# A change to a kernel

A Trainium2 kernel in raw Bass. Each change is traced through the code before it is run; then its result is given, and at the end why.

## The inputs

From the reference program:

~~~python
D_MODEL = 1024
BATCH = 1
SEQ = 1024
DEPTH = 2
GRID_W = 64
CTX_LEN = 256
HEAD_DIM = 64
N_EVEN = (DEPTH + 1) // 2
N_ODD = DEPTH // 2
NA_HEADS = 8
NA_WIN_H_MAX = 8
NA_WIN_W = 16
NA_WIDTH = NA_HEADS * HEAD_DIM
GLA_HEADS = 4
GLA_DK = 64
GLA_DV = 128
GLA_KW = GLA_HEADS * GLA_DK
GLA_VW = GLA_HEADS * GLA_DV
GLA_GATE_RANK = 16
GLA_TAU = 16.0
GLA_CHUNK = 64
AB_SIZES = (NA_WIDTH, NA_WIDTH, NA_WIDTH, GLA_KW, GLA_KW, GLA_VW, GLA_VW, GLA_GATE_RANK, GLA_GATE_RANK)
IN_AB = 3 * NA_WIDTH + 2 * GLA_KW + 2 * GLA_VW + 2 * GLA_GATE_RANK
SWA_HEADS = 16
SWA_KV_HEADS = 4
SWA_GROUP = SWA_HEADS // SWA_KV_HEADS
SWA_WINDOW = 128
SWA_BLOCK = 128
IN_C = (SWA_HEADS + 2 * SWA_KV_HEADS) * HEAD_DIM
D_FF = 2816
CONV_W = 3
ROPE_BASE = 10000.0
ROPE_AXIS_DIM = HEAD_DIM // 2
EPS = 1e-6
NEG_INF = -1e30
kernel_name = 'hybrid_na_gla_swa_prefix_dit_trunk'
_drawn_inputs = setup_inputs
def setup_inputs(seed: int = 0) -> dict:
    key = jax.random.key(seed)
    ks = iter(jax.random.split(key, 32))
    f32 = jnp.float32
    D = D_MODEL
    def w(shape, fan_in, s=1.0):
        return jax.random.normal(next(ks), shape, f32) * (s * fan_in ** -0.5)
    def gain(shape):
        return 1.0 + 0.1 * jax.random.normal(next(ks), shape, f32)
    def small(shape, s=0.02):
        return s * jax.random.normal(next(ks), shape, f32)
    return {
        'x': jax.random.normal(next(ks), (BATCH, SEQ, D), f32),
        'c': jax.random.normal(next(ks), (BATCH, D), f32),
        'ctx': jax.random.normal(next(ks), (BATCH, CTX_LEN, D), f32),
        'c_ctx': jax.random.normal(next(ks), (D,), f32),
        'w_mod': w((DEPTH, D, 6 * D), D, 0.5),
        'b_mod': small((DEPTH, 6 * D)),
        'g_mix_pre': gain((DEPTH, D)),
        'g_mix_post': gain((DEPTH, D)),
        'g_ffn_pre': gain((DEPTH, D)),
        'g_ffn_post': gain((DEPTH, D)),
        'w_out': w((DEPTH, D, D), D),
        'w_up': w((DEPTH, D, 2 * D_FF), D),
        'conv_w': w((DEPTH, CONV_W, 2 * D_FF), CONV_W),
        'conv_b': small((DEPTH, 2 * D_FF)),
        'w_down': w((DEPTH, D_FF, D), D_FF),
        'w_in_ab': w((N_EVEN, D, IN_AB), D),
        'na_rpb': small((N_EVEN, NA_HEADS, 2 * NA_WIN_H_MAX - 1, 2 * NA_WIN_W - 1), 0.1),
        'gla_wa2': w((N_EVEN, 2, GLA_GATE_RANK, GLA_KW), GLA_GATE_RANK),
        'gla_ba': small((N_EVEN, 2, GLA_KW), 0.1),
        'gla_g': gain((N_EVEN, GLA_VW)),
        'w_in_c': w((N_ODD, D, IN_C), D),
        'swa_sink': jax.random.normal(next(ks), (N_ODD, SWA_HEADS), f32),
    }
def setup_inputs(seed=0):
    import zlib
    import numpy as np
    out = dict(_drawn_inputs(seed))
    spreads = {}
    factors = {'conv_b': 5.324, 'na_rpb': 8.0, 'gla_ba': 4.537, 'swa_sink': 8.0}
    for name, (base, spread) in spreads.items():
        noise = np.random.default_rng([zlib.crc32(name.encode()), seed]).standard_normal(out[name].shape)
        drawn = base * np.exp(spread * noise) if base else spread * noise
        out[name] = jnp.asarray(drawn.astype(out[name].dtype))
    for name, factor in factors.items():
        out[name] = (out[name] * factor).astype(out[name].dtype)
    return out
~~~

## The kernel

This version passes the check below. Parts that the changes do not touch are left out, as marked.

~~~python
from contextlib import ExitStack
import concourse.bass as bass
from concourse import mybir
from concourse.alu_op_type import AluOpType as ALU
ACT = mybir.ActivationFunctionType
AX_X = mybir.AxisListType.X
F32 = mybir.dt.float32
F32R = mybir.dt.float32r
ds = bass.ds
P = 128
D = 1024
KD = D // P
LAT, CTXN = 1024, 256
TOK = LAT + CTXN
LAT_TILES, CTX_TILES = LAT // P, CTXN // P
GRID_W = 64
HEAD = 64
DEPTH = 2
NA_HEADS, NA_ROWS, NA_WIN = 8, 8, 16
NAW = NA_HEADS * HEAD
# ... lines 21 to 23 left out
SWA_HEADS, KV, GROUP = 16, 4, 4
IN_C = (SWA_HEADS + 2 * KV) * HEAD
DFF = 2816
FT = DFF // P
# ... lines 28 to 30 left out
SCALE = HEAD ** -0.5
# ... lines 32 to 47 left out
EDGE_SLOTS, INNER_SLOTS = 15, 9
BIAS_COLS = (EDGE_SLOTS + INNER_SLOTS) * GRID_W
class Net:
    def __init__(self, ins, scratch):
        self.x, self.c, self.ctx, self.c_ctx, self.w_mod, self.b_mod = (
            ins[n] for n in ("x", "c", "ctx", "c_ctx", "w_mod", "b_mod"))
        self.g_mix_pre, self.g_mix_post, self.g_ffn_pre, self.g_ffn_post, self.w_out, self.w_up = (
            ins[n] for n in ("g_mix_pre", "g_mix_post", "g_ffn_pre", "g_ffn_post", "w_out", "w_up"))
        self.conv_w, self.conv_b, self.w_down, self.w_in_ab, self.na_rpb, self.gla_wa2 = (
            ins[n] for n in ("conv_w", "conv_b", "w_down", "w_in_ab", "na_rpb", "gla_wa2"))
        self.gla_ba, self.gla_g, self.w_in_c, self.swa_sink, self.const_d, self.rope_d = (
# ... lines 59 to 66 stand in the diff
    return lambda name, shape: ctx.enter_context(nc.psum_tensor(name, shape, F32))
def sems(nc, net, ctx, stage):
    net.last_stage, net.this_stage = net.this_stage, []
    def make(name):
        s = ctx.enter_context(nc.semaphore(f"{stage}_{name}"))
        net.this_stage.append(s.num)
# ... lines 73 to 84 left out
def param_runs(net):
# ... lines 86 to 97 left out
    for name, count in PARAM_ROWS:
        done = 0
        while done < count:
            at = PCOL[name] + done
            n = min(count - done, P - at % P)
# ... lines 103 to 115 stand in the diff
        BR = NA_HEADS * EDGE_SLOTS
        pad = sb("rpb_pad", [BR, P])
        slid = sb("rpb_slid", [GRID_W, BR, GRID_W])
        table = sb("rpb_table", [P, BR, GRID_W])
        never = sb("never", [P, NA_HEADS, GRID_W])
        ps_b = [pb(f"ps_b{r}", [P, 512]) for r in range(2)]
        pad_set, b_mm, b_done = sem("pad_set"), sem("b_mm"), sem("b_done")
# ... lines 123 to 129 stand in the diff
        with nc.Block() as block:
            @block.sync
            def _(sp):
                sp.dma_start(net.const[:], net.const_d).then_inc(const_in, 16)
                for tile, part, n, src in runs:
# ... lines 135 to 147 stand in the diff
                    n = min(P, N_PCOL - i * P)
                    t = pe.transpose(ps_cols[:, i, 0:n], rows[0:n, i, :], net.ident[0:n, 0:n])
# ... lines 150 to 163 stand in the diff
                        flat = slid[:].rearrange("p r c -> p (r c)")
                        for n in range(B_STEPS):
                            if n >= 2:
# ... lines 167 to 172 stand in the diff
                pool.memset(net.half[:], -0.5).then_inc(half_set, 1)
                pool.memset(never[:], 8 * NEG).then_inc(half_set, 1)
                pool.memset(pad[:], 0.0).then_inc(pad_set, 1)
                pool.wait_ge(pad_set, 1)
                width = 2 * NA_WIN - 1
                at = GRID_W - NA_WIN
                pool.dma_start(pad[:, at:at + width], net.na_rpb[0].rearrange("h r c -> (h r) c")).then_inc(pad_in, 16)
                pool.wait_ge(pad_in, 16)
                pool.dma_start(net.rpb_rows_d[0:BR, :], pad[:]).then_inc(pad_out, 16)
# ... lines 182 to 189 left out
                dst = net.bias_d.rearrange("h p n -> p h n")
# ... lines 191 to 201 left out
            def _(act):
                act.wait_ge(cols_done, 1)
                act.activation(cond[:], param(net, "c", 0, 2 * KD).rearrange("p (s k) -> p k s", s=2), ACT.Silu).then_inc(cond_done, 1)
            @block.vector
            def _(dve):
                dve.sem_inc(chunk_out, 2)
# ... lines 208 to 219 stand in the diff
                        for n in range(B_STEPS):
                            dst = table[:, 8 * n:8 * n + 8, :]
                            dve.wait_ge(b_mm, n + 1)
                            dve.scalar_tensor_tensor(dst, ps_b[n % 2][:].rearrange("p (r c) -> p r c", r=8), 1.0 / SCALE, ok,
# ... lines 224 to 232 stand in the diff
                        part = [mod[:, layer, (3 * site + n) * KD:(3 * site + n + 1) * KD, :] for n in range(3)]
                        gain = [param(net, g, layer * KD, KD).unsqueeze(2).to_broadcast([P, KD, 2]) for g in (pre, post)]
                        dve.tensor_copy(net.shift[:, layer, site], part[0]).then_inc(derived, 1)
                        dve.scalar_tensor_tensor(net.scale[:, layer, site], part[1], 1.0, gain[0], ALU.add, ALU.mult).then_inc(derived, 1)
                        dve.tensor_tensor(net.gate[:, layer, site], part[2], gain[1], ALU.mult).then_inc(derived, 1)
                    taps = param(net, "conv_w", layer * 3 * 2 * FT, 3 * 2 * FT).rearrange("p (t f) -> p f t", t=3)
                    dve.tensor_copy(net.conv[:, layer, :, 0:3], taps).then_inc(derived, 1)
                    dve.tensor_copy(net.conv[:, layer, :, 3], param(net, "conv_b", layer * 2 * FT, 2 * FT)).then_inc(derived, 1)
                dve.wait_ge(derived, 1 + DEPTH * 8)
def project_stage(nc, net, name, layer, site, tiles, weights, out_T, kind, pairs, tail=None):
    NT = len(tiles)
    T = NT * P
# ... lines 245 to 251 left out
    with ExitStack() as ctx:
        sb, pb, sem = sbuf(nc, ctx), psum(nc, ctx), sems(nc, net, ctx, name)
# ... lines 254 to 264 left out
        x_in = [sem(f"x_in{g}") for g in range(len(segs))]
        w_in = [sem(f"w_in{s}") for s in range(2)]
        sq, ms, rstd, hn, tr, mod1, h_ready = (sem(n) for n in ("sq", "ms", "rstd", "hn", "tr", "mod1", "h_ready"))
        whi, wlo, mm, conv1, act_gate, dve_step, out_ready, taps = (sem(n) for n in (
            "whi", "wlo", "mm", "conv1", "act_gate", "dve_step", "out_ready", "taps"))
        evac = [sem(f"evac{r}") for r in range(2)]
        stored = [sem(f"stored{n}") for n in range(2 if kind == "ffn" else 4)]
        STEPS = 4 * len(streams) + 1
# ... lines 273 to 277 left out
        with nc.Block() as block:
            @block.sync
            def _(sp):
                def load(i, s):
                    for a, b, src in cols(i, s):
                        sp.dma_start(raw[s][:, :, a:b], w_view[:, :, src]).then_inc(w_in[s], 16)
                def store(i, s):
                    if kind == "ffn":
                        sp.wait_ge(out_ready, i * 2 + s + 1)
                        sp.dma_start(out_T[ds(i * (2 * P) + s * P, P), 0:T], buf[4 + s]).then_inc(stored[s], 16)
                    else:
                        for r in range(2):
                            sp.wait_ge(evac[r], i * 2 + (s + 2))
                            sp.dma_start(out_T[ds(i * (4 * P) + (2 * s + r) * P, P), 0:T], buf[2 * s + r]).then_inc(stored[2 * s + r], 16)
                for done in stored:
                    sp.sem_inc(done, 16)
# ... lines 294 to 303 left out
                if tail:
                    sp.wait_ge(wlo, 2 * bodies - 1)
                    sp.dma_start(raw[0][:, :, 0:P], w_view[:, :, tail[0]:tail[0] + P]).then_inc(w_in[0], 16)
                for s in range(2):
                    store(bodies - 1, s)
                if tail:
                    sp.wait_ge(evac[0], 1 + pairs + 1)
                    rows = tail[0] + P - tail[1]
                    sp.dma_start(out_T[tail[1]:tail[1] + rows, 0:T], buf[0][P - rows:P, :]).then_inc(stored[0], 16)
                for n, done in enumerate(stored):
                    sp.wait_ge(done, 16 * (1 + bodies + (bool(tail) and n == 0)))
            @block.scalar
            def _(act):
# ... lines 317 to 327 left out
                for u, (g, c) in enumerate(units):
# ... lines 329 to 333 left out
                    act.activation(hf[u % 2][:, 0:b - a], ps_t[u % 2][:, 0:b - a], ACT.Identity,
                                   scale=net.scale[:, layer, site, c, stream:stream + 1],
                                   bias=net.shift[:, layer, site, c, stream:stream + 1]).then_inc(mod1, 1)
# ... lines 337 to 340 left out
                def evacuate(i, s):
                    if kind == "ffn":
                        act.wait_ge(taps, i * 2 + s + 1)
                        act.wait_ge(dve_step, i * (2 * STEPS) + ((s + 1) * STEPS))
                        for r in range(2):
                            act.wait_ge(mm, i * 4 + (2 * s + r + 5))
                            act.activation(buf[2 * s + r], ps[r][:, 0:T], ACT.Identity, scale=tap[s][:, r, 1:2],
                                           bias=tap[s][:, r, 3:4]).then_inc(conv1, 1)
# ... lines 349 to 379 left out
            def _(dve):
# ... lines 381 to 401 left out
                def evacuate(i, s):
                    if kind == "ffn":
                        base = 2 * STEPS + s * STEPS
                        step = 0
                        for r in range(2):
                            dve.wait_ge(conv1, i * 4 + (2 * s + r + 1))
                            for tapn, shift in ((0, -1), (2, 1)):
                                for lo, hi, _ in streams:
                                    dst = buf[2 * s + r][:, max(lo - shift, lo):min(hi - shift, hi)]
                                    src = ps[r][:, max(lo + shift, lo):min(hi + shift, hi)]
                                    last = tapn == 2 and hi == T
# ... lines 413 to 481 left out
def close_stage(nc, net, name, layer, site, src_T, weights, width, x_tiles, out_tiles):
# ... lines 483 to 488 left out
    with ExitStack() as ctx:
        sb, pb, sem = sbuf(nc, ctx), psum(nc, ctx), sems(nc, net, ctx, name)
# ... lines 491 to 507 left out
        base = net.tiles_stored * 16 // 2
# ... lines 509 to 521 left out
        with nc.Block() as block:
# ... lines 523 to 537 left out
            def _(pool):
# ... lines 539 to 548 left out
                for s in range(2):
                    pool.wait_ge(stored[s], base + 16 * (NT // 2))
# ... lines 551 to 569 left out
            def _(dve):
                dve.sem_inc(lo, 4)
# ... lines 572 to 579 left out
                for g, (t0, t1) in enumerate(groups):
# ... lines 581 to 589 left out
                    for t in range(t0, t1):
                        dve.wait_ge(sq, t + 1)
                        dve.tensor_scalar(stat[:, 1, t:t + 1], stat[:, 0, t:t + 1], 1.0 / D, EPS, ALU.mult, ALU.add).then_inc(ms, 1)
                        dve.wait_ge(rstd, t + 1)
                        if t >= 2:
                            dve.wait_ge(stored[t % 2], base + 16 * (t // 2))
                        dve.scalar_tensor_tensor(yt[:, t % 2, :], ps[t - t0][:], stat[:, 2, t:t + 1], gate[:, int(t >= LAT_TILES), :],
                                                 ALU.mult, ALU.mult).then_inc(scaled, 1)
                        dve.wait_ge(scaled, t + 1)
                        dve.wait_ge(x_in, 16 * t1)
                        dve.tensor_tensor(yt[:, t % 2, :], yt[:, t % 2, :], xt[:, t - t0, :], ALU.add).then_inc(added, 1)
            @block.tensor
            def _(pe):
                pe.sem_inc(mm, 2)
                for s in range(streams):
# ... lines 605 to 609 left out
                    pe.wait_ge(diag_used, (s + 1) * KD)
                    pe.sem_inc(gate_mm, 1)
                pe.wait_ge(gate_set, streams)
                for g, (t0, t1) in enumerate(groups):
                    def multiply(J, b, s, first, last):
# ... lines 615 to 626 left out
                        if last:
                            pe.wait_ge(y_done, t1)
                            pe.sem_inc(mm, 1)
# ... lines 630 to 632 left out
def attention_stage(nc, net, name, proj, y_T, banded):
    GROUPS = KV if banded else NA_HEADS // 2
    BODIES = GROUPS // 2
    CHUNKS = 2 if banded else 1
    T_OUT = LAT if banded else TOK
    HALF = P // 2
# ... lines 639 to 645 stand in the diff
        yb = [sb(f"{name}_yb{n}", [P, CHUNKS * P]) for n in range(2)]
        prob = [sb(f"{name}_prob{n}", [P, 832]) for n in range(2)]
        pt = [sb(f"{name}_pt{n}", [P, 7 * P]) for n in range(2)]
        mx = sb(f"{name}_mx", [P, 3, 2])
        den = sb(f"{name}_den", [P, 4, 3])
        if banded:
            q_sw = [sb(f"{name}_q_sw{r}", [P, CHUNKS, LAT]) for r in range(2)]
            k_sw = [sb(f"{name}_k_sw{r}", [P, LAT]) for r in range(2)]
            rope = sb(f"{name}_rope", [P, 2, LAT])
            sink_all = sb(f"{name}_sink_all", [P, SWA_HEADS])
            sink8 = [sb(f"{name}_sink8{r}", [P, GROUP]) for r in range(2)]
        else:
            bias = [sb(f"{name}_bias{r}", [P, 2, BIAS_COLS]) for r in range(2)]
        ps_s = [pb(f"{name}_ps_s{n}", [P, 1024]) for n in range(2)]
        ps_p = pb(f"{name}_ps_p", [P, 1024])
        ps_o = pb(f"{name}_ps_o", [P, 512])
# ... lines 662 to 679 stand in the diff
                lat = (max(tile - 1, 0) * P, min(tile + 2, LAT_TILES) * P)
                c0 = CCOL["swa_mask"] + (P if tile == 0 else 0)
                u["bias"] = net.const[:, c0:c0 + lat[1] - lat[0]]
            else:
                first, second = (min(max(row - NA_ROWS // 2, 0), LAT // GRID_W - NA_ROWS) for row in (2 * tile, 2 * tile + 1))
# ... lines 685 to 688 left out
                u["bias"] = bias[r][:, head, slot * GRID_W:(slot + n) * GRID_W]
            keys, blocks = [], []
            at = 0
            for a, b in (lat, (LAT, TOK)):
# ... lines 693 to 703 stand in the diff
        tiles = range(T_OUT // P)
        units = [unit(r, tile, head) for r in range(2) for tile in tiles for head in range(heads)]
        U = len(units)
# ... lines 707 to 709 left out
        front_of = [0]
        for w in units:
            front_of.append(front_of[-1] + (2 if w["bias"] is not None else 1))
# ... lines 713 to 719 stand in the diff
            @block.sync
            def _(sp):
                def load(i, r):
                    g = i * 2 + r
                    inc = lambda d: d.then_inc(ld[r], 16)
                    if banded:
                        qr = proj[ds(i * (2 * GROUP * HEAD) + r * GROUP * HEAD, GROUP * HEAD), :]
                        kr = proj[ds(i * (2 * HEAD) + (SWA_HEADS + r) * HEAD, HEAD), :]
                        vr = proj[ds(i * (2 * HEAD) + (SWA_HEADS + KV + r) * HEAD, HEAD), :]
                        swap = qr.rearrange("(c h two) t -> two h c t", c=2, two=2)
                        kswap = kr.rearrange("(h two) t -> two h t", two=2)
                        inc(sp.dma_start(q[r][:], qr.rearrange("(c p) t -> p c t", c=2)[:, :, 0:LAT]))
# ... lines 732 to 743 stand in the diff
                    sp.wait_ge(y_ev, i * Y + ((r + 1) * YG + 1))
                    rows = y_T[ds(i * (2 * CHUNKS * P) + r * CHUNKS * P, CHUNKS * P), 0:T_OUT]
                    sp.dma_start(rows.rearrange("(c p) t -> p c t", c=CHUNKS), yt[r][:]).then_inc(stored[r], 16)
                for r in range(2):
                    sp.sem_inc(stored[r], 16)
                if banded:
                    sp.dma_start(rope[:], net.rope_d.rearrange("n p t -> p n t")).then_inc(rope_in, 16)
                    sp.dma_start(sink_all[:], net.swa_sink[0:1, :].to_broadcast([P, SWA_HEADS])).then_inc(rope_in, 16)
# ... lines 752 to 758 left out
                    store(BODIES - 1, r)
                for r in range(2):
                    sp.wait_ge(stored[r], 16 * (1 + BODIES))
# ... lines 762 to 790 stand in the diff
                    for n, (a, b) in enumerate(V_GROUPS):
                        if n:
                            pe.wait_ge(v_ev, i * (2 * len(V_GROUPS)) + (r * len(V_GROUPS) + n))
                        pe.sem_inc(turning, 1)
                        for t in range(a, b):
                            rows = HEAD if banded else P
                            m = pe.transpose(ps_y[:, (t - a) * VW_:(t - a + 1) * VW_], vt[r][0:rows, t * P:(t + 1) * P],
                                             net.ident[0:rows, 0:rows])
                        m.then_inc(v_tr, 1)
                    pe.wait_ge(v_ev, i * (2 * len(V_GROUPS)) + ((r + 1) * len(V_GROUPS)))
# ... lines 801 to 807 stand in the diff
                    m.then_inc(scores, 1)
                def transpose(i, u):
                    w = units[u]
                    pe.wait_ge(pt_a, i * U + (u + 1))
                    pe.wait_ge(pt_b, i * U + (u + 1))
                    pe.wait_ge(probs, i * U + (u + 3))
                    for j, (at, n, _) in enumerate(w["blocks"]):
                        m = pe.transpose(ps_p[0:n, j * P:(j + 1) * P], prob[u % 2][:, at:at + n], net.ident)
                    m.then_inc(trans, 1)
                def output(i, u):
                    w = units[u]
                    pe.wait_ge(normed, i * U + (u + 1))
                    pe.wait_ge(pt_a, i * U + (u + 2))
# ... lines 821 to 827 stand in the diff
                    pe.wait_ge(normed, i * U + (heads * (y + 1) + 1))
                    for c in range(CHUNKS):
                        m = pe.transpose(ps_y[:, c * P:(c + 1) * P], yb[y % 2][:, c * P:(c + 1) * P], net.ident)
                    m.then_inc(y_tr, 1)
                with pe.Fori(0, BODIES) as i:
# ... lines 833 to 846 left out
            def _(act):
                act.sem_inc(probs, 2)
                act.sem_inc(pt_b, 1)
                act.sem_inc(y_ev, 1)
# ... lines 851 to 855 left out
                def exponentials(i, u):
# ... lines 857 to 859 left out
                    if banded:
                        act.activation(den[:, u % 4, 1:2], sink8[w["r"]][:, w["head"]:w["head"] + 1], ACT.Exp,
                                       bias=mx[:, 2, u % 2:u % 2 + 1], scale=SCALE).then_inc(sinks, 1)
                    act.activation(prob[u % 2][:, 0:w["n"]], ps_s[u % 2][:, 0:w["n"]], ACT.Exp, bias=mx[:, 2, u % 2:u % 2 + 1],
                                   scale=SCALE, accum_out=den[:, u % 4, 0:1]).then_inc(probs, 1)
                def copy_b(i, u):
# ... lines 866 to 868 left out
                    if n > 4:
                        act.activation(pt[u % 2][:, 4 * P:n * P], ps_p[:, 4 * P:n * P], ACT.Copy).then_inc(pt_b, 1)
                    else:
                        act.sem_inc(pt_b, 1)
# ... lines 873 to 889 left out
            @block.vector
            def _(dve):
                dve.sem_inc(pt_a, 1)
# ... lines 893 to 898 stand in the diff
                def maximum(i, u):
                    w = units[u]
                    s, lat, n = ps_s[u % 2], w["lat"], w["n"]
# ... lines 902 to 905 left out
                    if w["bias"] is not None:
                        dve.sem_inc(held, 1)
                        dve.tensor_tensor_reduce(s[:, 0:lat], s[:, 0:lat], w["bias"], 1.0, row[0], ALU.add, ALU.max, row[1])\
# ... lines 909 to 916 left out
                    else:
                        dve.tensor_scalar(row[2], top, -SCALE, None, ALU.mult).then_inc(maxed, 1)
                def copy_a(i, u):
# ... lines 920 to 922 left out
                    dve.tensor_copy(pt[u % 2][:, 0:n * P], ps_p[:, 0:n * P]).then_inc(pt_a, 1)
                R = 2 if banded else 1
                def normalise(i, u):
# ... lines 926 to 928 left out
                    if banded:
                        dve.tensor_tensor(d[0], d[0], d[1], ALU.add).then_inc(recip, 1)
                        dve.wait_ge(recip, i * (R * U) + (R * u + 1))
                    dve.reciprocal(d[2], d[0]).then_inc(recip, 1)
# ... lines 933 to 939 stand in the diff
                        if banded and u % UG == 0 and u < U:
                            r = u // UG
                            dve.tensor_scalar(sink8[r][:], sink_all[:, ds(i * (2 * GROUP) + r * GROUP, GROUP)], 1.0, None,
                                              ALU.mult).then_inc(zeroed, 1)
# ... lines 944 to 950 left out
def gla_stage(nc, net, name, proj, y_T):
# ... lines 952 to 959 left out
    with ExitStack() as ctx:
        sb, pb, sem = sbuf(nc, ctx), psum(nc, ctx), sems(nc, net, ctx, name)
# ... lines 962 to 983 left out
        ps_o = [pb(f"{name}_ps_o", [P, 512])[:], bank_z[:, 0:512]]
        ps_t = [bank_z[:, 512:1024], bank_z[:, 1024:1536]]
        (z_in, qk_in, v_in, r_in, masks, z_mm, z_abs, z_exp, z_ln, z_min, la_done, silu, gated, v_tr, v_ev, scanned, e1, e2,
         e3, diff, qt_done, kt_done, kd_done, decs, kd_tr, kd_ev, att_mm, att_s, ds_mm, st, st_pe, o_mm, o_ev, o_sum, sq, ms,
         rstd, normed, y_tr, y_ev, stored) = (sem(n) for n in (
# ... lines 989 to 997 left out
        with nc.Block() as block:
            @block.sync
            def _(sp):
                rows = lambda base, n: proj[base:base + n, :]
                for d in range(2):
                    sp.dma_start(zt[d][:], rows(base_z + d * RANK, RANK)).then_inc(z_in, 16)
                sp.dma_start(wa[:], net.gla_wa2[0].rearrange("d k n -> k d n")).then_inc(z_in, 16)
                sp.dma_start(vf[:], rows(base_v, VW).rearrange("(h p) t -> p h t", p=P)).then_inc(v_in, 16)
                sp.dma_start(qf[:], rows(base_q, KW).rearrange("(h p) t -> p h t", p=P)).then_inc(qk_in, 16)
                sp.dma_start(kf[:], rows(base_k, KW).rearrange("(h p) t -> p h t", p=P)).then_inc(qk_in, 16)
                sp.dma_start(sr[:], rows(base_r, VW).rearrange("(h p) t -> p h t", p=P)).then_inc(r_in, 16)
# ... lines 1009 to 1011 left out
                sp.dma_start(out[:, :, cut * P:TOK], sr[:, :, cut * P:TOK]).then_inc(stored, 16)
# ... lines 1013 to 1016 left out
            def _(pool):
# ... lines 1018 to 1026 left out
                for n, t in enumerate(order[1]):
                    pool.wait_ge(ms, n + 1)
                    pool.tensor_tensor(stat[:, 2, t, :], stat[:, 1, t, :], net.half[:, 0:GLA_HEADS], ALU.pow).then_inc(rstd, 1)
            @block.tensor
            def _(pe):
# ... lines 1032 to 1071 left out
                def increments(N, d, t):
                    for x, half in enumerate(halves[d]):
# ... lines 1074 to 1076 left out
                        rows = hp_rows[half]
# ... lines 1078 to 1176 left out
            def _(dve):
# ... lines 1178 to 1186 left out
                for h in range(GLA_HEADS):
                    dve.tensor_scalar(sr[:, h, :], sr[:, h, :], param(net, "gla_g", h, 1), None, ALU.mult).then_inc(gated, 1)
# ... lines 1189 to 1192 left out
                for d in range(2):
# ... lines 1194 to 1209 left out
                    dve.scalar_tensor_tensor(qt[:], qf[:], DK ** -0.5, e[:], ALU.mult, ALU.mult).then_inc(qt_done, 1)
                    dve.wait_ge(e3, d + 1)
                    dve.tensor_tensor(kd, kd, kf[:], ALU.mult).then_inc(kd_done, 1)
                    dve.wait_ge(e2, d + 1)
                    dve.tensor_tensor(kt, kf[:], e[:], ALU.mult).then_inc(kt_done, 1)
                    dve.wait_ge(decs, d + 1)
                    def mask(N):
# ... lines 1217 to 1219 left out
                        for hp in range(2):
                            dve.tensor_tensor(att[N % 2][:, hp], ps_a[hp][:, 0:PAIRS * P].rearrange("p (c q) -> p c q", c=PAIRS),
                                              tri[d], ALU.mult).then_inc(att_s, 1)
                    def finish(n):
                        t = order[1][n]
                        dve.wait_ge(sq, GLA_HEADS * (n + 1))
                        dve.tensor_scalar(stat[:, 1, t, :], stat[:, 0, t, :], 1.0 / DV, EPS, ALU.mult, ALU.add).then_inc(ms, 1)
# ... lines 1227 to 1239 left out
                    for n, t in enumerate(order[d]):
# ... lines 1241 to 1260 left out
                        if d:
                            dve.wait_ge(o_mm, N + 1)
                            dve.tensor_tensor(o[:, t, :], ps_o[N % 2], o[:, t, :], ALU.add).then_inc(o_sum, 1)
# ... lines 1264 to 1268 left out
                    if d:
                        gate(NT - 3)
                        finish(NT - 1)
                        gate(NT - 2)
# ... lines 1273 to 1279 stand in the diff
    with ExitStack() as ctx:
        sb = sbuf(nc, ctx)
        net.const = sb("const", [P, N_CONST])
        net.pcol = sb("pcol", [P, N_PCOL])
        net.shift, net.scale, net.gate = (sb(n, [P, DEPTH, 2, KD, 2]) for n in ("shift", "scale", "gate"))
        net.conv = sb("conv", [P, DEPTH, 2 * FT, 4])
        net.half = sb("half", [P, 4])
        net.tile_stored = [ctx.enter_context(nc.semaphore(f"tile_stored{n}")) for n in range(2)]
        net.tiles_stored = 0
        net.pad_in, net.pad_out, net.slid_in, net.b_stored = (
            ctx.enter_context(nc.semaphore(n)) for n in ("pad_in", "pad_out", "slid_in", "b_stored"))
        net.ident = net.const[:, CCOL["ident"]:CCOL["ident"] + P]
        tiles = lambda ap, n: [ap[t * P:(t + 1) * P, :] for t in range(n)]
        x0 = tiles(net.x[0], LAT_TILES) + tiles(net.ctx[0], CTX_TILES)
        x1, x2 = tiles(net.x1_d, LAT_TILES + CTX_TILES), tiles(net.x2_d, LAT_TILES + CTX_TILES)
        x3, x4 = tiles(net.x3_d, LAT_TILES), tiles(out[0], LAT_TILES)
        setup_stage(nc, net)
        project_stage(nc, net, "in0", 0, 0, x0, net.w_in_ab[0], net.proj0_d, "plain", (IN_AB - 2 * RANK) // (2 * P),
                      tail=(IN_AB - P, IN_AB - 2 * RANK))
        attention_stage(nc, net, "na", net.proj0_d, net.y0_d, False)
        gla_stage(nc, net, "gla", net.proj0_d, net.y0_d)
        close_stage(nc, net, "out0", 0, 0, net.y0_d, net.w_out[0], D, x0, x1)
        project_stage(nc, net, "up0", 0, 1, x1, net.w_up[0], net.hid0_d, "ffn", FT)
        close_stage(nc, net, "down0", 0, 1, net.hid0_d, net.w_down[0], DFF, x1, x2)
        project_stage(nc, net, "in1", 1, 0, x2, net.w_in_c[0], net.proj1_d, "plain", IN_C // (2 * P))
        attention_stage(nc, net, "swa", net.proj1_d, net.y1_d, True)
        close_stage(nc, net, "out1", 1, 0, net.y1_d, net.w_out[1], D, x2[:LAT_TILES], x3)
        project_stage(nc, net, "up1", 1, 1, x3, net.w_up[1], net.hid1_d, "ffn", FT)
        close_stage(nc, net, "down1", 1, 1, net.hid1_d, net.w_down[1], DFF, x3, x4)
_INS = ["x", "c", "ctx", "c_ctx", "w_mod", "b_mod", "g_mix_pre", "g_mix_post", "g_ffn_pre", "g_ffn_post", "w_out", "w_up",
        "conv_w", "conv_b", "w_down", "w_in_ab", "na_rpb", "gla_wa2", "gla_ba", "gla_g", "w_in_c", "swa_sink"]
def constants():
    import numpy as np
    i, j = np.arange(P)[:, None], np.arange(P)[None, :]
    cq, ck = np.arange(P)[:, None] % GRID_W, np.arange(GRID_W)[None, :]
    start = np.clip(cq - NA_WIN // 2, 0, GRID_W - NA_WIN)
    ok = (ck >= start) & (ck < start + NA_WIN)
    same = (i // CHUNK) == (j // CHUNK)
    key = np.arange(3 * P)[None, :] - P
    parts = {
# ... lines 1320 to 1329 left out
    cos, sin = np.cos(ang).T, np.sin(ang).T
    pair = (np.arange(P) % HEAD) // 2
    sign = np.where(np.arange(P) % 2 == 0, -1.0, 1.0)[:, None]
    rope = np.stack([cos[pair], sin[pair] * sign]).astype(np.float32)
    return const, rope
def kernel(**inputs):
    import numpy as np
    import concourse.bacc as bacc
    from concourse.bass_utils import run_bass_kernel_spmd
    nc = bacc.Bacc("TRN2", target_bir_lowering=False, num_devices=1)
    const, rope = constants()
    arrays = {f"in_{n}": np.ascontiguousarray(inputs[n]) for n in _INS}
    arrays["in_const_d"], arrays["in_rope_d"] = const, rope
    ins = {n[3:]: nc.dram_tensor(n, a.shape, mybir.dt.from_np(a.dtype), kind="ExternalInput").ap() for n, a in arrays.items()}
    scratch = {n: nc.dram_tensor(f"scratch_{n}", shape, F32, kind="Internal").ap() for n, shape in SCRATCH.items()}
    out = nc.dram_tensor("out_0", (1, LAT, D), F32, kind="ExternalOutput").ap()
    trunk(nc, ins, out, scratch)
    r = run_bass_kernel_spmd(nc, [arrays], core_ids=[0])
    return r.results[0]["out_0"]
~~~

## The check

Each version is built for the chip and then run in the instruction-level simulator with its race detector on. The run must end, and the outputs must be finite and agree with the reference within bounds. A version can fail by a data race, a semaphore race, a deadlock, NaN or inf, wrong values, a read of memory that it has not written, or a refusal by the build. The simulator fills memory that was never written with NaN and refuses most reads of bytes that still belong to an earlier tile.

## Change 1, to the kernel above

~~~diff
--- before.py
+++ after.py
@@ -59,8 +59,8 @@
             ins[n] for n in ("gla_ba", "gla_g", "w_in_c", "swa_sink", "const_d", "rope_d"))
         self.proj0_d, self.y0_d, self.x1_d, self.hid0_d, self.x2_d, self.proj1_d = (
             scratch[n] for n in ("proj0", "y0", "x1", "hid0", "x2", "proj1"))
-        self.y1_d, self.x3_d, self.hid1_d, self.bias_d, self.rpb_rows_d = (
-            scratch[n] for n in ("y1", "x3", "hid1", "bias", "rpb_rows"))
+        self.y1_d, self.x3_d, self.hid1_d, self.bias_d, self.rpb_rows_d, self.mod_d = (
+            scratch[n] for n in ("y1", "x3", "hid1", "bias", "rpb_rows", "mod"))
 def sbuf(nc, ctx):
     return lambda name, shape, dt=F32: ctx.enter_context(nc.sbuf_tensor(name, shape, dt))
 def psum(nc, ctx):
@@ -103,13 +103,16 @@
             yield at // P, at % P, n, src[name][done:done + n]
             done += n
 def setup_stage(nc, net):
-    JC = 6
-    CHUNKS = 6 * KD // JC
+    SLOTS = 4
+    CHUNKS = 6 * D // 512
+    MROWS = 2 * 6 * KD
     with ExitStack() as ctx:
         sb, pb, sem = sbuf(nc, ctx), psum(nc, ctx), sems(nc, net, ctx, "setup")
         rows = sb("param_rows", [P, P_TILES, P])
         cond = sb("cond", [P, KD, 2])
-        wm = [sb(f"w_mod{r}", [P, KD, JC * P]) for r in range(2)]
+        wm = [sb(f"w_mod{r}", [P, KD, 512]) for r in range(SLOTS)]
+        mod_row = sb("mod_row", [2, DEPTH, 6 * D])
+        mod_rows = sb("mod_rows", [MROWS, DEPTH, P])
         mod = sb("mod", [P, DEPTH, 6 * KD, 2])
         ps_cols = pb("ps_cols", [P, P_TILES, P])
         ps_mod = [pb(f"ps_mod{r}", [P, 512]) for r in range(2)]
@@ -123,7 +126,9 @@
         pad_in, pad_out, slid_in, b_stored = net.pad_in, net.pad_out, net.slid_in, net.b_stored
         B_STEPS = BR * GRID_W // 512
         const_in, rows_in = sem("const_in"), sem("rows_in")
-        w_in = [sem(f"w_in{r}") for r in range(2)]
+        w_in = [sem(f"w_in{r}") for r in range(SLOTS)]
+        row_out = [sem(f"row_out{n}") for n in range(DEPTH)]
+        rows_back, mod_t = sem("rows_back"), sem("mod_t")
         cols_t, cols_done, cond_done = sem("cols_t"), sem("cols_done"), sem("cond_done")
         chunk_done, chunk_out, derived, half_set = (sem(n) for n in ("chunk_done", "chunk_out", "derived", "half_set"))
         runs = list(param_runs(net))
@@ -135,13 +140,19 @@
                     sp.dma_start(rows[part:part + n, tile, :], src).then_inc(rows_in, 16)
                 for layer in range(DEPTH):
                     w = net.w_mod[layer].rearrange("(k p) n -> p k n", p=P)
-                    with sp.Fori(0, CHUNKS // 2) as i:
-                        for r in range(2):
-                            sp.wait_ge(chunk_done, i * 2 + (layer * CHUNKS + r + 1))
-                            sp.dma_start(wm[r][:], w[:, :, ds(i * (2 * JC * P) + r * JC * P, JC * P)]).then_inc(w_in[r], 16)
+                    with sp.Fori(0, CHUNKS // SLOTS) as i:
+                        for r in range(SLOTS):
+                            sp.wait_ge(chunk_done, i * SLOTS + (layer * CHUNKS + r + 1))
+                            sp.dma_start(wm[r][:], w[:, :, ds(i * (SLOTS * 512) + r * 512, 512)]).then_inc(w_in[r], 16)
+                for layer in range(DEPTH):
+                    sp.wait_ge(chunk_out, 2 + (layer + 1) * CHUNKS)
+                    sp.dma_start(net.mod_d[layer], mod_row[:, layer, :]).then_inc(row_out[layer], 16)
+                for layer in range(DEPTH):
+                    sp.wait_ge(row_out[layer], 16)
+                    sp.dma_start(mod_rows[:, layer, :], net.mod_d[layer].rearrange("s (j p) -> (s j) p", p=P)).then_inc(rows_back, 16)
             @block.tensor
             def _(pe):
-                pe.sem_inc(chunk_done, 2)
+                pe.sem_inc(chunk_done, SLOTS)
                 pe.wait_ge(const_in, 16)
                 pe.wait_ge(rows_in, 16 * len(runs))
                 for i in range(P_TILES):
@@ -150,14 +161,12 @@
                 t.then_inc(cols_t, 1)
                 pe.wait_ge(cond_done, 1)
                 for layer in range(DEPTH):
-                    with pe.Fori(0, CHUNKS // 2) as i:
-                        for r in range(2):
-                            pe.wait_ge(w_in[r], i * 16 + 16 * (layer * CHUNKS // 2 + 1))
-                            pe.wait_ge(chunk_out, i * 2 + (layer * CHUNKS + r + 1))
-                            for j in range(JC):
-                                for k in range(KD):
-                                    m = pe.matmul(ps_mod[r][:, 2 * j:2 * j + 2], wm[r][:, k, j * P:(j + 1) * P], cond[:, k, :],
-                                                  start=(k == 0), stop=(k == KD - 1))
+                    with pe.Fori(0, CHUNKS // SLOTS) as i:
+                        for r in range(SLOTS):
+                            pe.wait_ge(w_in[r], i * 16 + 16 * (layer * CHUNKS // SLOTS + 1))
+                            pe.wait_ge(chunk_out, i * SLOTS + (layer * CHUNKS + r + 1))
+                            for k in range(KD):
+                                m = pe.matmul(ps_mod[r % 2][0:2, :], cond[:, k, :], wm[r][:, k, :], start=(k == 0), stop=(k == KD - 1))
                             m.then_inc(chunk_done, 1)
                     if layer == 0:
                         pe.wait_ge(slid_in, 16)
@@ -167,6 +176,10 @@
                                 pe.wait_ge(b_done, 2 * (n - 1))
                             pe.matmul(ps_b[n % 2][:], net.const[0:GRID_W, CCOL["flip"]:CCOL["flip"] + P],
                                       flat[:, n * 512:(n + 1) * 512], start=True, stop=True).then_inc(b_mm, 1)
+                pe.wait_ge(rows_back, 16 * DEPTH)
+                for layer in range(DEPTH):
+                    m = pe.transpose(ps_mod[0][:, layer * P:layer * P + MROWS], mod_rows[:, layer, :], net.ident[0:MROWS, 0:MROWS])
+                m.then_inc(mod_t, 1)
             @block.gpsimd
             def _(pool):
                 clear_last_stage(pool, net)
@@ -208,12 +221,11 @@
                 dve.wait_ge(cols_t, 1)
                 dve.tensor_copy(net.pcol[:], ps_cols[:].rearrange("p i n -> p (i n)")[:, 0:N_PCOL]).then_inc(cols_done, 1)
                 for layer in range(DEPTH):
-                    with dve.Fori(0, CHUNKS // 2) as i:
-                        for r in range(2):
-                            dve.wait_ge(chunk_done, i * 2 + (layer * CHUNKS + r + 3))
-                            dst = mod[:, layer, ds(i * (2 * JC) + r * JC, JC), :]
-                            dve.tensor_scalar(dst, ps_mod[r][:, 0:2 * JC].rearrange("p (j s) -> p j s", s=2), 1.0, None,
-                                              ALU.mult).then_inc(chunk_out, 1)
+                    with dve.Fori(0, CHUNKS // SLOTS) as i:
+                        for r in range(SLOTS):
+                            dve.wait_ge(chunk_done, i * SLOTS + (layer * CHUNKS + r + 1 + SLOTS))
+                            dst = mod_row[:, layer, ds(i * (SLOTS * 512) + r * 512, 512)]
+                            dve.tensor_scalar(dst, ps_mod[r % 2][0:2, :], 1.0, None, ALU.mult).then_inc(chunk_out, 1)
                     if layer == 0:
                         ok, neg = (net.const[:, CCOL[n]:CCOL[n] + GRID_W].unsqueeze(1).to_broadcast([P, 8, GRID_W])
                                    for n in ("na_ok", "na_neg"))
@@ -224,9 +236,10 @@
                                                      ALU.mult, ALU.mult).then_inc(b_done, 1)
                             dve.wait_ge(b_done, 2 * n + 1)
                             dve.tensor_tensor(dst, dst, neg, ALU.add).then_inc(b_done, 1)
-                dve.wait_ge(chunk_out, 2 + DEPTH * CHUNKS)
                 bias = param(net, "b_mod", 0, DEPTH * 6 * KD).rearrange("p (l j o) -> p l j o", l=DEPTH, o=1)
-                dve.tensor_tensor(mod[:], mod[:], bias.to_broadcast([P, DEPTH, 6 * KD, 2]), ALU.add).then_inc(derived, 1)
+                vectors = ps_mod[0][:].rearrange("p (l n) -> p l n", n=P)[:, 0:DEPTH, 0:MROWS].rearrange("p l (s j) -> p l j s", s=2)
+                dve.wait_ge(mod_t, 1)
+                dve.tensor_tensor(mod[:], vectors, bias.to_broadcast([P, DEPTH, 6 * KD, 2]), ALU.add).then_inc(derived, 1)
                 dve.wait_ge(derived, 1)
                 for layer in range(DEPTH):
                     for site, (pre, post) in enumerate((("g_mix_pre", "g_mix_post"), ("g_ffn_pre", "g_ffn_post"))):
@@ -639,7 +652,7 @@
     with ExitStack() as ctx:
         sb, pb, sem = sbuf(nc, ctx), psum(nc, ctx), sems(nc, net, ctx, name)
         q = [sb(f"{name}_q{r}", [P, CHUNKS, T_OUT]) for r in range(2)]
-        k = [sb(f"{name}_k{r}", [P, TOK]) for r in range(2)]
+        k = [sb(f"{name}_k{r}", [P, 2, TOK]) for r in range(2)]
         vt = [sb(f"{name}_vt{r}", [P, TOK]) for r in range(2)]
         v = [sb(f"{name}_v{r}", [P, TOK // P, P]) for r in range(2)]
         yt = [sb(f"{name}_yt{r}", [P, CHUNKS, T_OUT]) for r in range(2)]
@@ -662,18 +675,17 @@
         ps_y = pb(f"{name}_ps_y", [P, 512])
         ld = [sem(f"ld{r}") for r in range(2)]
         stored = [sem(f"stored{r}") for r in range(2)]
-        held, turning = sem("held"), sem("turning")
+        held, turning, padded, v_padded = (sem(n) for n in ("held", "turning", "padded", "v_padded"))
         (scores, front, maxed, probs, trans, pt_a, pt_b, out_mm, recip, normed, y_tr, y_ev, v_tr, v_ev, zeroed,
          rotated, rope_in, sinks) = (sem(n) for n in (
              "scores", "front", "maxed", "probs", "trans", "pt_a", "pt_b", "out_mm", "recip", "normed", "y_tr", "y_ev",
              "v_tr", "v_ev", "zeroed", "rotated", "rope_in", "sinks"))
         def unit(r, tile, head):
             if banded:
-                chunk, half, kcol = head // 2, head % 2, 0
+                chunk, half, vcol = head // 2, head % 2, 0
             else:
-                chunk, half, kcol = 0, head, head * HEAD
-            rows = slice(half * HALF, (half + 1) * HALF)
-            u = {"r": r, "q": q[r][rows, chunk, tile * P:(tile + 1) * P], "head": head}
+                chunk, half, vcol = 0, head, head * HEAD
+            u = {"r": r, "vcol": vcol, "q": q[r][:, chunk, tile * P:(tile + 1) * P], "head": head}
             if tile >= LAT_TILES:
                 lat, u["bias"] = (0, 0), None
             elif banded:
@@ -693,11 +705,11 @@
                 done = a
                 while done < b:
                     n = min(b - done, 512 - at % 512)
-                    keys.append((at, n, k[r][rows, done:done + n]))
+                    keys.append((at, n, k[r][:, half, done:done + n]))
                     at, done = at + n, done + n
                 for t in range(a, b, P):
                     n = min(P, b - t)
-                    blocks.append((at - (b - a) + t - a, n, v[r][0:n, t // P, kcol:kcol + HEAD]))
+                    blocks.append((at - (b - a) + t - a, n, v[r][0:n, t // P, :]))
             u.update(keys=keys, blocks=blocks, n=at, lat=lat[1] - lat[0])
             return u
         heads = GROUP if banded else 2
@@ -713,7 +725,7 @@
         F = front_of[-1]
         V_GROUPS = [(t, min(t + 4, TOK // P)) for t in range(0, TOK // P, 4)]
         VW_ = HEAD if banded else P
-        N_LD = 10 if banded else 4
+        N_LD = 10 if banded else 5
         SWITCH = UG - 1
         TURNED = (SWITCH - 3) // heads
         with nc.Block() as block:
@@ -732,12 +744,15 @@
                         for two in range(2):
                             inc(sp.dma_start(q_sw[r][two::2], swap[1 - two, :, :, 0:LAT]))
                         for half in range(2):
-                            inc(sp.dma_start(k[r][half * HALF:(half + 1) * HALF, :], kr))
+                            inc(sp.dma_start(k[r][half * HALF:(half + 1) * HALF, half, :], kr))
                             for two in range(2):
                                 inc(sp.dma_start(k_sw[r][half * HALF + two:(half + 1) * HALF:2, :], kswap[1 - two, :, 0:LAT]))
                         inc(sp.dma_start(vt[r][0:HEAD, :], vr))
                     else:
-                        for dst, base in ((q[r][:, 0, :], 0), (k[r][:], NAW), (vt[r][:], 2 * NAW)):
+                        for half in range(2):
+                            kr = proj[ds(i * (2 * P) + r * P + NAW + half * HALF, HALF), :]
+                            inc(sp.dma_start(k[r][half * HALF:(half + 1) * HALF, half, :], kr))
+                        for dst, base in ((q[r][:, 0, :], 0), (vt[r][:], 2 * NAW)):
                             inc(sp.dma_start(dst, proj[ds(i * (2 * P) + r * P + base, P), :]))
                         inc(sp.dma_start(bias[r][:], net.bias_d[ds(i * 4 + 2 * r, 2)].rearrange("h p n -> p h n")))
                 def store(i, r):
@@ -762,29 +777,41 @@
             @block.gpsimd
             def _(pool):
                 clear_last_stage(pool, net)
+                for r in range(2):
+                    for half in range(2):
+                        pool.memset(k[r][(1 - half) * HALF:(2 - half) * HALF, half, :], 0.0).then_inc(padded, 1)
                 if not banded:
                     return
+                pool.wait_ge(padded, 4)
                 pool.wait_ge(rope_in, 32)
-                parts = 3
+                parts = 4
                 with pool.Fori(0, BODIES) as i:
                     for r in range(2):
                         pool.wait_ge(ld[r], i * (16 * N_LD) + 16 * N_LD)
                         base = r * 3 * parts
-                        ops = [(q[r][:, 0, :], q_sw[r][:, 0, :]), (q[r][:, 1, :], q_sw[r][:, 1, :]), (k[r][:, 0:LAT], k_sw[r][:])]
+                        ops = [(q[r][:, c, :], q_sw[r][:, c, :], slice(0, P)) for c in range(CHUNKS)]
+                        for half in range(2):
+                            rows = slice(half * HALF, (half + 1) * HALF)
+                            ops.append((k[r][rows, half, 0:LAT], k_sw[r][rows, :], rows))
                         n = 0
-                        for x, xs in ops:
-                            pool.tensor_tensor(xs, xs, rope[:, 1, :], ALU.mult).then_inc(rotated, 1)
-                            pool.tensor_tensor(x, x, rope[:, 0, :], ALU.mult).then_inc(rotated, 1)
+                        for x, xs, rows in ops:
+                            cos, sin = (rope[rows, j, :] for j in range(2))
+                            pool.tensor_tensor(xs, xs, sin, ALU.mult).then_inc(rotated, 1)
+                            pool.tensor_tensor(x, x, cos, ALU.mult).then_inc(rotated, 1)
                             n += 2
                             pool.wait_ge(rotated, i * (6 * parts) + (base + n))
                             pool.tensor_tensor(x, x, xs, ALU.add).then_inc(rotated, 1)
                             n += 1
+                            pool.wait_ge(rotated, i * (6 * parts) + (base + n))
             @block.tensor
             def _(pe):
                 pe.sem_inc(trans, 2)
                 pe.sem_inc(out_mm, 2)
                 pe.sem_inc(y_tr, 2)
                 pe.wait_ge(zeroed, 1)
+                pe.wait_ge(padded, 4)
+                if banded:
+                    pe.wait_ge(v_padded, 2)
                 def values(i, r):
                     pe.wait_ge(ld[r], i * (16 * N_LD) + 16 * N_LD)
                     pe.wait_ge(y_ev, i * Y + (r * TURNED + 1))
@@ -801,7 +828,7 @@
                 def score(i, u):
                     w = units[u]
                     if banded and u % UG == 0:
-                        pe.wait_ge(rotated, i * 18 + 9 * (w["r"] + 1))
+                        pe.wait_ge(rotated, i * 24 + 12 * (w["r"] + 1))
                     pe.wait_ge(probs, i * U + (u + 1))
                     for at, n, keys in w["keys"]:
                         m = pe.matmul(ps_s[u % 2][:, at:at + n], w["q"], keys, start=True, stop=True)
@@ -821,7 +848,7 @@
                     pe.wait_ge(pt_b, i * U + (u + 2))
                     last = len(w["blocks"]) - 1
                     for j, (_, n, val) in enumerate(w["blocks"]):
-                        m = pe.matmul(ps_o[:, 0:HEAD], pt[u % 2][0:n, j * P:(j + 1) * P], val, start=(j == 0), stop=(j == last))
+                        m = pe.matmul(ps_o[:, 0:P], pt[u % 2][0:n, j * P:(j + 1) * P], val, start=(j == 0), stop=(j == last))
                     m.then_inc(out_mm, 1)
                 def turn(i, y):
                     pe.wait_ge(y_ev, i * Y + (y + 1))
@@ -893,6 +920,8 @@
                 dve.sem_inc(normed, 1)
                 dve.memset(ps_p[:], 0.0).then_inc(zeroed, 1)
                 if banded:
+                    for r in range(2):
+                        dve.memset(v[r][:, :, HEAD:P], 0.0).then_inc(v_padded, 1)
                     dve.wait_ge(rope_in, 32)
                     dve.tensor_scalar(sink_all[:], sink_all[:], 1.0 / SCALE, None, ALU.mult).then_inc(zeroed, 1)
                     dve.wait_ge(zeroed, 2)
@@ -933,7 +962,7 @@
                     dve.wait_ge(y_tr, i * Y + (y + 1))
                     dve.wait_ge(out_mm, i * U + (u + 3))
                     dve.wait_ge(recip, i * (R * U) + (R * u + R))
-                    dve.tensor_scalar(yb[y % 2][:, w["head"] * HEAD:(w["head"] + 1) * HEAD], ps_o[:, 0:HEAD], d[2], None,
+                    dve.tensor_scalar(yb[y % 2][:, w["head"] * HEAD:(w["head"] + 1) * HEAD], ps_o[:, w["vcol"]:w["vcol"] + HEAD], d[2], None,
                                       ALU.mult).then_inc(normed, 1)
                 with dve.Fori(0, BODIES) as i:
                     for u in range(U + 2):
@@ -1273,7 +1302,8 @@
                         gate(NT - 1)
 SCRATCH = {"proj0": (IN_AB, TOK), "y0": (D, TOK), "x1": (TOK, D), "hid0": (DFF, TOK), "x2": (TOK, D),
            "proj1": (IN_C, TOK), "y1": (D, TOK), "x3": (LAT, D), "hid1": (DFF, TOK),
-           "bias": (NA_HEADS, P, BIAS_COLS), "rpb_rows": (P, P)}
+           "bias": (NA_HEADS, P, BIAS_COLS), "rpb_rows": (P, P),
+           "mod": (DEPTH, 2, 6 * D)}
 def trunk(nc, ins, out, scratch):
     net = Net(ins, scratch)
     net.this_stage = []
~~~

### Trace

1. Hunks in order.
 - `Net` and `SCRATCH` gain `mod_d`, DRAM `(2, 2, 6144)`.
 - `setup_stage`: `SLOTS = 4`, `CHUNKS = 12`, `MROWS = 96`; four `wm` slots of `[P, 8, 512]`; `mod_row [2, 2, 6144]`; `mod_rows [96, 2, 128]`; semaphores `w_in[0..3]`, `row_out[0..1]`, `rows_back`, `mod_t`.
 - SP, PE and DVE loops of the modulation: operands swapped, rows stored to DRAM, reloaded and transposed into `ps_mod[0]`.
 - `attention_stage`: `k` becomes `[P, 2, TOK]` with one plane per half; `padded` and `v_padded`; scores contract over 128 rows; the output takes 128 value columns; `vcol` picks 64 of them.
 - `N_LD` becomes 5 when not banded; rotation has `parts = 4`, so 12 per r and 24 per trip.

2. Setup space, per partition. `wm` 4 × 16384 = 65536; `mod_row` 49152; `mod_rows` 1024; `rpb_slid` and `rpb_table` 30720 each; `never` 2048; `rpb_pad` 512; `mod` 768. That is 180480 bytes. The widths of `const`, `pcol` and `param_rows` are not printed, so the total cannot be closed. The Trainium skill's SBUF page gives about 208 KiB usable, 212992 bytes, which leaves some 32 KB for a few small tables.

3. Does slot reuse of `wm` hold? SP waits `chunk_done, i * SLOTS + (layer * CHUNKS + r + 1)`, with a seed of 4. Chunks 0 to 3 need 1 to 4 and pass. Chunk 4 (i=1, r=0) needs 5, which is seed plus chunk 0 finished. Chunk 23 (layer 1, i=2, r=3) needs 24, which is chunks up to 19. Each is the previous user of the slot. PE waits `w_in[r]` at `i * 16 + 16 * (layer * CHUNKS // SLOTS + 1)`: 16, 32, 48, then 64, 80, 96, one load per slot per trip, and the next load on a slot starts only after the previous one was consumed.

4. `ps_mod[r % 2]`: PE at chunk c waits `chunk_out` >= c + 1 with a seed of 2, so chunk c − 2 has been evacuated, the previous user of that bank since SLOTS is even. DVE waits `chunk_done` >= c + 5, which is the seed 4 plus c + 1 chunks. At c=23 that is 28 = 4 + 24. These agree.

5. Operands: `pe.matmul(ps_mod[r % 2][0:2, :], cond[:, k, :], wm[r][:, k, :], ...)`. Stationary `[128, 2]`, moving `[128, 512]`, output `[2, 512]`, one 2 KiB bank. One accumulation group with `start` at k=0. DVE copies `[2, 512]` from PSUM into a dynamic slice of `mod_row`, offset i·2048 + r·512, last end 2·2048 + 1536 + 512 = 6144. In bounds.

6. Is the DRAM round trip ordered? SP waits `chunk_out` at 2 + 12 = 14 and 26; DVE completes its writes in order, so 14 means all of layer 0. Then each store raises its own `row_out[layer]`, and SP waits for 16 before the reload of that layer. The two reloads share `rows_back`, but PE waits only for the total, 32, so a partial mix cannot meet it.

7. Transpose layout. `"s (j p) -> (s j) p"` gives row s·48 + j; 48·128 = 6144, so the merge is uniform. `pe.transpose` takes `[96, 128]` with the 96 × 96 identity to `[128, 96]` at columns 0 and 128. DVE views `[:, 0:2, 0:96]` as `p l j s`, shape `[P, 2, 48, 2]`, equal to `mod`. No unwritten column is read. Column n = j·128 + p matches the old meaning of `mod[p, l, j, s]`.

8. The removed line is `dve.wait_ge(chunk_out, 2 + DEPTH * CHUNKS)`, which guarded DVE's reads of `mod`. `mod` is now written only by the add, which waits `mod_t`, and `derived` 1 guards the later readers. PE rewrites `ps_mod[0]` after `rows_back`, which follows `chunk_out` 26, so no evacuation is still reading. `pcol` is ordered before the add through `cols_done`, `cond_done` and `chunk_done`. Could this chain lock? SP's loads depend on PE chunks only, PE's last wait depends on SP and DVE work that precedes it, and DVE's wait comes after its last evacuation: no cycle.

9. `k` planes. Pool's memset hits rows `(1 - half) * HALF:(2 - half) * HALF` of plane `half`: rows 64–127 of plane 0, rows 0–63 of plane 1. Loads hit rows 0–63 of plane 0, rows 64–127 of plane 1. Disjoint, and together they cover the plane. PE waits `padded` 4 before anything and `ld[r]` in `values`. Later trips rewrite only the data rows, so the zeros persist.

10. Scores: `q[r][:, chunk, ...]` against `k[r][:, half, ...]`. The other half's q rows are loaded and finite, and meet zeros. Load counts: not banded 2 + 2 + 1 = 5 = `N_LD`; banded 1 + 2 + 2·3 + 1 = 10. The row base `NAW + half * HALF` selects the same rows as the old whole load.

11. Rotation: four ops of three increments. For r=0 the waits are 2, 3, 5, 6, 8, 9, 11, 12; r=1 starts at base 12; the next trip at 24. PE waits `i * 24 + 12 * (r + 1)`: 12, 24, 36, 48. Shapes: `k[r][rows, half, 0:LAT]`, `k_sw[r][rows, :]` and `rope[rows, j, :]` are all `[64, 1024]` and start in the same quadrant. The rope repeats with `% HEAD`, so rows 64–127 carry the same angles. The add waits for both products, which satisfies the cross-core caution for GpSimd.

12. Values: banded `v[r][:, :, HEAD:P]` is zeroed by DVE with `v_padded`, and PE waits 2. The lines that evacuate into `v` are left out; `VW_ = HEAD` and the old operand `v[...][kcol:kcol + HEAD]` with kcol 0 place the data in columns 0–63. Not banded, `VW_ = P` fills all 128. Output is `ps_o[:, 0:P]`, 512 bytes of a bank, rewritten only after `normed, i * U + (u + 1)`. `normalise` reads `vcol` 0 or 64 with width 64, the proper head.

13. Attention space grows by 10240 bytes for `k`. Banded the large buffers add to q 16384, k 20480, vt 10240, v 10240, yt 16384, q_sw 16384, k_sw 8192, rope 8192, plus about 16 KB of others: far below the limit. The SP waits before a later trip's loads are left out; every printed count that changed has a changed partner.

14. Weighing: nothing found fails. The riskiest new access is PE's transposed `mod_rows` overwriting `ps_mod[0]`, closed by `pe.wait_ge(rows_back, 16 * DEPTH)`, with the readers closed by `dve.wait_ge(mod_t, 1)`. Residual risk lies in the unprinted reload waits and `v` evacuation. The forecast is a pass.

Verdict before the run: it passes the check (chance of passing: 90 in 100).

### Result

The version passed the check.

## Why change 1 passed

A near version failed with a semaphore race:

~~~text
SemaphoreRace: SP (I-156) waits for semaphore $115 setup_row_out >= 16, which can be met by SP (I-152) (incremented it to 16) and also by SP (I-154) (incremented it to 32): on hardware the wait may pass after either.
~~~

From that version to this one (the hunks that bear on the fault; 2 others are left out):

~~~diff
--- before.py
+++ after.py
@@ -128,5 +128,6 @@
         const_in, rows_in = sem("const_in"), sem("rows_in")
         w_in = [sem(f"w_in{r}") for r in range(SLOTS)]
-        row_out, rows_back, mod_t = sem("row_out"), sem("rows_back"), sem("mod_t")
+        row_out = [sem(f"row_out{n}") for n in range(DEPTH)]
+        rows_back, mod_t = sem("rows_back"), sem("mod_t")
         cols_t, cols_done, cond_done = sem("cols_t"), sem("cols_done"), sem("cond_done")
         chunk_done, chunk_out, derived, half_set = (sem(n) for n in ("chunk_done", "chunk_out", "derived", "half_set"))
@@ -146,7 +147,7 @@
                 for layer in range(DEPTH):
                     sp.wait_ge(chunk_out, 2 + (layer + 1) * CHUNKS)
-                    sp.dma_start(net.mod_d[layer], mod_row[:, layer, :]).then_inc(row_out, 16)
+                    sp.dma_start(net.mod_d[layer], mod_row[:, layer, :]).then_inc(row_out[layer], 16)
                 for layer in range(DEPTH):
-                    sp.wait_ge(row_out, 16 * (layer + 1))
+                    sp.wait_ge(row_out[layer], 16)
                     sp.dma_start(mod_rows[:, layer, :], net.mod_d[layer].rearrange("s (j p) -> (s j) p", p=P)).then_inc(rows_back, 16)
             @block.tensor
~~~

The round trip of the modulation rows through `net.mod_d` is where this could most easily break. SP issues both stores, `sp.dma_start(net.mod_d[layer], mod_row[:, layer, :])`, before it waits for either to land, so two DMAs can be in flight.

The near version gave both `.then_inc(row_out, 16)` and waited for `16 * (layer + 1)`. The first wait, `setup_row_out >= 16`, could be met by I-152 or by I-154, as the message names. They are the layer 0 and layer 1 stores, the only two that raise it, and I-156 is the first wait, the only one that asks for 16. The reload of layer 0 could then have read rows not yet stored.

The rule comes from the message, and the Trainium skill's DMA page agrees: two DMAs in flight that share a semaphore can fill each other's count, so each needs its own when a wait counts only one of them and the other's increment is ordered neither after that wait nor after the counted increment. Here `row_out[layer]` receives one 16 and `sp.wait_ge(row_out[layer], 16)` has one possible source.

The reloads still share `rows_back`. That is sound, because the only wait on it, `pe.wait_ge(rows_back, 16 * DEPTH)`, asks for 32, the sum of both. The same wait, coming after `chunk_out` 26, also keeps the transposes off `ps_mod[0]` until every evacuation is done.

On a chip. No chip run of this version is shown, and a pass in the simulator leaves that open.

The trace in hindsight. The forecast was right. Step 6 decided it: each store raises its own `row_out[layer]`, and the shared `rows_back` is waited on only for its total of 32. The near version's message confirms that the first of these was needed.

Step 14 named the transposes into `ps_mod[0]` as the riskiest access, while the near version broke at the stores of step 6; both were closed by the right lines. Steps 2, 12 and 13 rested partly on left-out lines: the table widths, the evacuation into `v`, and SP's waits before later loads. The pass settles the last two of those doubts for the simulator only.

To carry over. When a change sends several DMAs out before waiting for the first, check whether any wait asks for less than the total of a semaphore they share. Such a partial wait needs a semaphore per DMA, or per group of DMAs waited for together, unless each increment that it does not count is ordered after the wait or after the increments that it counts, while a wait for the full sum does not.
